# Transformer block: two gated FFNs around windowed and full causal attention

A Trainium2 kernel in raw Bass, and a series of changes to it. Each change is traced through the code, then its result is given.

SP streams 158 weight panels through four `raw` slots; ACT rounds each into `w_hi`, DVE subtracts to get `w_lo`, and PE multiplies with three matmuls per product. `hi_ready`, `lo_ready` and `panel_used` count panels, so a `raw` slot is refilled only after its panel's subtraction, and a `w_hi` or `w_lo` slot only after its last matmul. Between sections a chain per token tile runs: ACT sums squares, Pool forms the inverse RMS, DVE scales, adds the residual and normalises, and PE transposes the result back. Attention makes four passes of 16 units in which turning lags the scores by two units and the values product by three. PE, ACT and DVE share the eight PSUM banks, and only counting semaphores order their accesses across engines.

## The inputs

The reference program's inputs, by name, type and shape:

~~~text
x: float32 [1, 512, 1024]
ffn1_pre_g: float32 [1, 1024]
ffn1_w_gate: float32 [1, 1024, 2816]
ffn1_w_up: float32 [1, 1024, 2816]
ffn1_w_down: float32 [1, 2816, 1024]
ffn1_post_g: float32 [1, 1024]
mix_pre_g: float32 [1, 1024]
w_in: float32 [1, 1024, 2304]
rel_bias: float32 [32, 16]
moba_out_g: float32 [1, 512]
swa_sinks: float32 [1, 8]
swa_out_g: float32 [1, 512]
w_out: float32 [1, 1024, 1024]
mix_post_g: float32 [1, 1024]
ffn2_pre_g: float32 [1, 1024]
ffn2_w_gate: float32 [1, 1024, 2816]
ffn2_w_up: float32 [1, 1024, 2816]
ffn2_w_down: float32 [1, 2816, 1024]
ffn2_post_g: float32 [1, 1024]
~~~

## The kernel

This version passes the check below. Parts that the changes do not touch are left out, as marked.

~~~python
import math
from contextlib import ExitStack
import numpy as np
import concourse.bass as bass
from concourse import mybir
ALU = mybir.AluOpType
ACT = mybir.ActivationFunctionType
F32 = mybir.dt.float32
F32R = mybir.dt.float32r
BF16 = mybir.dt.bfloat16
P = 128
D = 1024
T = 512
F = 2816
KD = D // P
NT = T // P
NF = F // P
HD = 64
W_MOBA = 512
W_SWA = 512
BUCKETS = 32
MAX_DISTANCE = 128
WINDOW = 128
EPS = 1e-6
NEG = -1e30
BIG = 3.0e38
SCALE = HD ** -0.5
RING = 4
UP1 = 0
DOWN1 = UP1 + 2 * NF
IN = DOWN1 + NF
OUT = IN + 18
UP2 = OUT + D // P
DOWN2 = UP2 + 2 * NF
PANELS = DOWN2 + NF
LEAD = 2
PAIRS = 4
UNITS = 16
DRAIN = 3
AT_SQUARE, AT_NORMALISE, AT_TURN, AT_SPLIT = (11, 12, 13, 14), (12, 14, 15, 16), (14, 16, 17, 18), (14, 17, 18, 19)
SPLIT_AT = (1, 5, 9, 13)
LAST_SPLIT_AT = (1, 3, 5, 15)
WARM_UP = 30
TAB = 640
def bucket_ranges():
    exact = BUCKETS // 2
    def bucket(n):
        if n < exact:
            return n
        large = exact + int(np.float32(np.log(np.float32(n) / np.float32(exact)) / np.float32(math.log(MAX_DISTANCE / exact)))
                            * np.float32(BUCKETS - exact))
        return min(large, BUCKETS - 1)
    of = [bucket(n) for n in range(T)]
    return [(of.index(b), T - of[::-1].index(b)) for b in range(BUCKETS)]
def build(nc, x, ffn1_pre_g, ffn1_w_gate, ffn1_w_up, ffn1_w_down, ffn1_post_g, mix_pre_g, w_in, rel_bias,
# ... lines 56 to 58 left out
    with ctx:
        def sb(name, shape, dt=F32, scope=ctx):
            return scope.enter_context(nc.sbuf_tensor(name, shape, dt))
        def sem(name):
            return ctx.enter_context(nc.semaphore(name))
        ps = ctx.enter_context(nc.psum_tensor("ps", [P, 8, 512], F32))
# ... lines 65 to 112 left out
        PITCH = 24 * TAB
        scratch = nc.dram_tensor("bias_rows", (P * PITCH,), F32, kind="Internal").ap()
# ... lines 115 to 134 left out
        pT_in_psum, pT_by_act, pT_by_dve = sem("pT_in_psum"), sem("pT_by_act"), sem("pT_by_dve")
        pv_done, rinv_done, att_done = sem("pv_done"), sem("rinv_done"), sem("att_done")
        ssa_done, rsa_done, an_ready = sem("ssa_done"), sem("rsa_done"), sem("an_ready")
        aT_in_psum, aT_hi_ready, aT_lo_ready = sem("aT_in_psum"), sem("aT_hi_ready"), sem("aT_lo_ready")
        out_stored = sem("out_stored")
        dve_held = sem("dve_held")
        def bank2(tok):
            return ps[:, 2 * tok:2 * tok + 2, :].rearrange("p b n -> p (b n)")
        def att_cols(h):
            return slice(W_MOBA, D) if h < NT else slice(0, W_MOBA)
        def att_bank(h):
            return 1 if h < NT else 6 + h % 2
        def unit(k):
            win, e, qt = k < 8, k // 4 % 2, k % 4
            return win, e, qt, list(range(max(qt - 1, 0), qt + 1)) if win else list(range(qt + 1))
        def lagging(i, k, lag):
            return (i, k - lag) if k >= lag else (i - 1, k - lag + UNITS)
        def has_lagging(k, lag, first):
            return k - lag < UNITS and (k >= lag or not first)
        def wait_loaded(eng, c, i=0):
            n = c // RING + i + 1
            if c % RING == 0 and c >= IN:
                n = n + (c // RING + i - IN // RING if c < UP2 else UP2 // RING - 1 - IN // RING)
            eng.wait_ge(raw_loaded[c % RING], 16 * n)
        def wait_split(eng, c, i=0):
            eng.wait_ge(hi_ready, c + 4 * i + 1)
            eng.wait_ge(lo_ready, c + 4 * i + 1)
        def stationary_weights(c):
            return [w[:, c % RING, :].rearrange("p (k f) -> p k f", f=P) for w in (w_hi, w_lo)]
        block = ctx.enter_context(nc.Block())
        def hold_here(eng, counter):
            eng.sem_inc(counter, 1)
        @block.sync
        def _(sp):
            def load_x(t):
                sp.dma_start(xres[:, t, :], x[0, t * P:(t + 1) * P, :]).then_inc(x_loaded[t], 16)
            def wait_free(c, i):
                sp.wait_ge(lo_ready, c + 4 * i - RING + 1)
            def column_panel(c, i, w, col, free=True):
                if free:
                    wait_free(c, i)
                sp.dma_start(raw[:, c % RING, :].rearrange("p (k f) -> p k f", f=P),
                             w[0, :, bass.ds(col, P)].rearrange("(k p) f -> p k f", p=P)) \
                    .then_inc(raw_loaded[c % RING], 16)
            def row_panel(c, i, w, row):
                wait_free(c, i)
                parts = 2 if c % RING == 0 and IN <= c < UP2 else 1
                for n in range(parts):
                    cols = slice(n * (D // parts), (n + 1) * (D // parts))
                    sp.dma_start(raw[:, c % RING, cols], w[0, bass.ds(row, P), cols]).then_inc(raw_loaded[c % RING], 16)
            def up_panels(base, w_gate, w_up):
                if base == 0:
                    for j in range(RING):
                        load_x(j)
                        if j % 2 == 0:
                            continue
                        for p in (j - 1, j):
                            column_panel(p, 0, (w_gate, w_up)[p % 2], p // 2 * P, free=False)
                with sp.Fori(1 if base == 0 else 0, NF // 2) as i:
                    for j in range(RING):
                        column_panel(base + j, i, (w_gate, w_up)[j % 2], (2 * i + j // 2) * P)
            def down_panels(base, w):
                for d in range(2):
                    row_panel(base + d, 0, w, d * P)
                with sp.Fori(0, (NF - 2) // RING) as i:
                    for j in range(RING):
                        row_panel(base + 2 + j, i, w, (2 + 4 * i + j) * P)
# ... lines 202 to 214 left out
                for j in range(3):
                    column_panel(c + 1 + j, i, w_in, j * W_MOBA + i * P)
            for d in range(D // P):
                row_panel(OUT + d, 0, w_out, (d + W_MOBA // P) * P % D)
            up_panels(UP2, ffn2_w_gate, ffn2_w_up)
            down_panels(DOWN2, ffn2_w_down)
            for t in range(NT - 1):
                sp.wait_ge(x_ready, 2 * NT + t + 1)
                sp.dma_start(out[0, t * P:(t + 1) * P, :], xres[:, t, :]).then_inc(out_stored, 16)
            for half in range(2):
                cols = slice(D // 2 * half, D // 2 * (half + 1))
                sp.wait_ge(x_ready, 3 * NT + half)
                sp.dma_start(out[0, (NT - 1) * P:, cols], xres[:, NT - 1, cols]).then_inc(out_stored, 16)
            sp.wait_ge(out_stored, 16 * (NT + 1))
        @block.gpsimd
        def _(pool):
            def gain(dst, src, done, c0=0, n=D):
                pool.dma_start(dst[:, c0:c0 + n], src.to_broadcast([P, n])).then_inc(done, 16)
            gain(g_a, ffn1_pre_g, gain_a)
            nc.gpsimd.memset(expo[:, :], -0.5).then_inc(const_ready, 1)
            nc.gpsimd.memset(ident[:, :], 0.0).then_inc(const_ready, 1)
            pool.wait_ge(const_ready, 2)
            nc.gpsimd.affine_select(out=ident[:, :], in_=ident[:, :], compare_op=ALU.not_equal, fill=1.0, base=0,
                                    pattern=[[-1, P]], channel_multiplier=1).then_inc(ident_ready, 1)
            n_ms = [0]
            def inverse_rms(ss, ms, rs, done, scale):
                eps = EPS * (4 if scale == 4.0 / D else 1)
                nc.gpsimd.tensor_scalar(ms, ss, scale, eps, ALU.mult, ALU.add).then_inc(ms_done, 1)
                n_ms[0] += 1
                pool.wait_ge(ms_done, n_ms[0])
                nc.gpsimd.tensor_tensor(rs, ms, expo[:, 0:ms.shape[1]], ALU.pow).then_inc(done, 1)
            def pre(n):
                pool.wait_ge(ssx_done, n + 1)
                inverse_rms(ssx[:, n:n + 1], msx[:, n:n + 1], rsx[:, n:n + 1], rsx_done, 1.0 / D)
            def of_att(h):
                pool.wait_ge(ssa_done, h + 1)
                inverse_rms(ssa[:, h:h + 1], msa[:, h:h + 1], rsa[:, h:h + 1], rsa_done, 1.0 / W_MOBA)
            def post(m, scale):
                pool.wait_ge(ssy_done, m + 1)
                inverse_rms(ssy[:, m:m + 1], msy[:, m:m + 1], rsy[:, m:m + 1], rsy_done, scale)
            for t in range(NT):
# ... lines 256 to 264 left out
            pool.wait_ge(small_loaded, 48)
            nc.gpsimd.tensor_scalar(nsink[:, :], sinks[:, :], -1.0, None, ALU.mult).then_inc(nsink_ready, 1)
            for b, (first, end) in enumerate(bucket_ranges()):
                nc.gpsimd.tensor_copy(rows[:, :, T - end:T - first],
# ... lines 269 to 279 left out
            for t in range(NT):
                post(t, 4.0 / D)
                pre(4 + t)
            pool.wait_ge(branch_done, 4)
            gain(g_b, mix_post_g, gain_b)
            pool.wait_ge(xn_ready, 8)
# ... lines 286 to 303 left out
            def two_rows(offset, pitch, n):
                return skewed[:, bass.ds(offset, 2 * pitch)].rearrange("q (e r) -> q e r", e=2)[:, :, 0:n]
# ... lines 306 to 316 left out
        def _(pe):
            def three_passes(dst, a, b, start, stop):
                nc.tensor.matmul(dst, a[0], b[0], start=start, stop=False)
                nc.tensor.matmul(dst, a[0], b[1], start=False, stop=False)
                return nc.tensor.matmul(dst, a[1], b[0], start=False, stop=stop)
            def columns_product(c, bank, ks=range(KD), tokens=slice(0, T)):
                w = stationary_weights(c)
                for k in ks:
                    last = three_passes(ps[:, bank, tokens], [v[:, k, :] for v in w],
                                        [xT_hi[:, k, tokens], xT_lo[:, k, tokens]], k == 0, k == KD - 1)
                return last
            def first_panels(c, banks, n):
                for half in range(2):
                    pe.wait_ge(xT_hi_ready, 2 * (n + 2 * half + 2))
                    pe.wait_ge(xT_lo_ready, 2 * (n + 2 * half + 2))
                    for j in range(RING):
                        if half == 0:
                            wait_split(pe, c + j)
                        last = columns_product(c + j, banks[j], tokens=slice(T // 2 * half, T // 2 * (half + 1)))
                        if half == 1:
                            last.then_inc(panel_used, 1)
                        elif j in (0, 2):
                            transposes(n + 2 + j // 2)
            def up_tile(base, i, t):
                before = 0 if base == UP1 else NF
                pe.wait_ge(h_done, before + 2 * i + t - 1)
                for side in range(2):
                    wait_split(pe, base + 2 * t + side, i)
                    columns_product(base + 2 * t + side, 2 * side + t).then_inc(panel_used, 1)
            def up(base, n):
                first_panels(base, (0, 2, 1, 3), n)
                with pe.Fori(1, NF // 2) as i:
                    for t in range(2):
                        up_tile(base, i, t)
            def row_products(c, act_hi, act_lo, tok, start, stop, halves=(0, 1)):
                lhs = [act_hi[:, tok * P:(tok + 1) * P], act_lo[:, tok * P:(tok + 1) * P]]
                for half in halves:
                    cols = slice(512 * half, 512 * half + 512)
                    last = three_passes(ps[:, 2 * tok + half, :], lhs,
                                        [w_hi[:, c % RING, cols], w_lo[:, c % RING, cols]], start, stop)
                return last
            def down_panel(base, d, i=0, start=False):
# ... lines 359 to 363 left out
                for tok in (2, 3, 0, 1):
                    if start and tok == 0:
                        pe.wait_ge(h_done, NF if base == DOWN1 else 2 * NF)
                    last = row_products(c, hs_hi[:, d % RING, :], hs_lo[:, d % RING, :], tok, start, False)
                last.then_inc(panel_used, 1)
            def transposes(n):
                tok = n % NT
                pe.wait_ge(xn_ready, n + 1)
                for k in range(KD):
                    last = nc.tensor.transpose(ps[:, 2 * tok + k // 4, k % 4 * P:(k % 4 + 1) * P],
                                               xn[:, n % 2, k * P:(k + 1) * P], ident[:, :])
                last.then_inc(xT_in_psum, 1)
            def last_rows(c0, acts, chain, staged=None):
                for tok in range(NT):
                    for j in range(RING):
                        if tok == 0:
                            wait_split(pe, c0 + j)
                            if staged is not None:
                                pe.wait_ge(hs_hi_ready, staged + j + 1)
                                pe.wait_ge(hs_lo_ready, staged + j + 1)
                        a_hi, a_lo = acts(j)
                        last = row_products(c0 + j, a_hi, a_lo, tok, False, j == RING - 1)
                        if tok == NT - 1:
                            last.then_inc(panel_used, 1)
                        elif j == RING - 1:
                            last.then_inc(y_done, 1)
                        if chain is not None and tok >= 2 and j == 1:
                            transposes(chain + tok - 2)
            def down(base, chain):
                for d in range(2):
                    down_panel(base, d, start=d == 0)
                with pe.Fori(0, (NF - 2) // RING - 1) as i:
                    for j in range(RING):
                        down_panel(base, 2 + j, i)
                d0 = NF - RING
                last_rows(base + d0, lambda j: (hs_hi[:, (d0 + j) % RING, :], hs_lo[:, (d0 + j) % RING, :]), chain,
                          (0 if base == DOWN1 else NF) + d0)
            pe.wait_ge(ident_ready, 1)
            for _ in range(WARM_UP):
                nc.tensor.transpose(ps[:, 7, 0:P], ident[:, :], ident[:, :])
            for t in range(2):
                transposes(t)
            up(UP1, 0)
            down(DOWN1, 4)
            def values_to_tokens():
                for tok in range(NT):
                    last = nc.tensor.transpose(ps[:, 1, tok * P:(tok + 1) * P], vT[:, tok * P:(tok + 1) * P], ident[:, :])
                last.then_inc(turned_values, 1)
            def project(i, k, following):
                j = k // 4
                if k == 9:
                    pe.wait_ge(vT_ready, i + 2)
                    values_to_tokens()
                if j >= (4 if following else 2):
                    return
                if k == 0:
                    wait_split(pe, IN + 4, i)
                if k == 4:
                    pe.wait_ge(qm_ready, i + 1)
                    wait_split(pe, IN + 5, i)
                if k == 8:
                    pe.wait_ge(km_ready, i + 1)
                    wait_split(pe, IN + 6, i)
                if k == 12:
                    pe.wait_ge(vm_ready, i + 1)
                    wait_split(pe, IN + 7, i)
                last = columns_product(IN + 4 + j, j % 2, [2 * (k % 4), 2 * (k % 4) + 1])
                if k % 4 == 3:
                    last.then_inc(panel_used, 1)
            def scores(i, k):
                win, e, qt, kts = unit(k)
                g = UNITS * i + k
                if k == 0:
                    pe.wait_ge(qs_ready, i + 1)
                if k == 1 and isinstance(i, int) and i == 0:
                    pe.wait_ge(qm_ready, 1)
                if k == 8:
                    pe.wait_ge(km_ready, i + 1)
# ... lines 442 to 460 left out
                last.then_inc(pT_in_psum, 1)
            def values(i, k, first):
                win, e, qt, kts = unit(k)
                pe.wait_ge(pT_by_act if k % 2 == 0 else pT_by_dve, 8 * i + k // 2 + 1)
                if qt == 0 and (k >= 8 or not first):
                    pe.wait_ge(att_done, 4 * i + k // 4 - 1)
                if k == 0 and first:
                    pe.wait_ge(vs_ready, 1)
                if k == 8:
                    pe.wait_ge(vm_ready, i + 1)
                v = vs if win else vm
                for n, kt in enumerate(kts):
                    last = nc.tensor.matmul(ps[:, 6 + k // 4 % 2, qt * HD:(qt + 1) * HD], pT[:, k % 2, n * P:(n + 1) * P],
                                            v[:, kt, HD * e:HD * e + HD], start=n == 0, stop=n == len(kts) - 1)
                last.then_inc(pv_done, 1)
            first_panels(IN, (0, 1, 2, 3), 4)
            pe.wait_ge(vT_ready, 1)
            values_to_tokens()
            pe.wait_ge(ks_ready, 1)
            def att_transposes(h):
                pe.wait_ge(an_ready, h + 1)
                if h == 0:
                    pe.wait_ge(vm_ready, PAIRS)
                elif h < NT:
                    pe.wait_ge(aT_lo_ready, h)
                elif h < NT + 2:
                    pe.wait_ge(att_done, 4 * PAIRS)
                else:
                    pe.wait_ge(aT_lo_ready, h - 1)
                for n in range(4):
                    last = nc.tensor.transpose(ps[:, att_bank(h), n * P:(n + 1) * P],
                                               xn[:, h % 4 // 2, (h % 2 * 4 + n) * P:(h % 2 * 4 + n + 1) * P], ident[:, :])
                last.then_inc(aT_in_psum, 1)
            def window_rows(d, tok, halves=(0, 1)):
                k = W_MOBA // P + d
                return row_products(OUT + d, xT_hi[:, k, :], xT_lo[:, k, :], tok, d == 0, False, halves)
            def window_output(k):
                if 15 <= k < 15 + RING:
                    d = k - 15
                    if k == 15:
                        pe.wait_ge(km_ready, PAIRS)
                        pe.wait_ge(aT_hi_ready, 1)
                        pe.wait_ge(aT_lo_ready, 1)
                    wait_split(pe, OUT + d)
                    window_rows(d, 0, (0,))
                if k in AT_TURN:
                    att_transposes(AT_TURN.index(k))
            def attention(i, first, following):
                for k in range(UNITS if following else UNITS + DRAIN):
                    if k < UNITS:
                        scores(i, k)
                    if has_lagging(k, 2, first):
                        turn(*lagging(i, k, 2), first)
                    if has_lagging(k, 3, first):
                        values(*lagging(i, k, 3), first)
                    if k < UNITS:
                        project(i, k, following)
                    if not following:
                        window_output(k)
            attention(0, True, True)
            with pe.Fori(1, PAIRS - 1) as i:
                attention(i, False, True)
            attention(PAIRS - 1, False, False)
            for d in range(RING):
                for tok in (1, 2):
                    if d == 0:
                        pe.wait_ge(aT_lo_ready, tok + 1)
                    if d == 0 and tok == 1:
                        pe.wait_ge(logits_done, PAIRS * UNITS)
                    elif d == 0:
                        pe.wait_ge(pT_by_act, PAIRS * UNITS // 2)
                        pe.wait_ge(pT_by_dve, PAIRS * UNITS // 2)
                    window_rows(d, tok)
                if d == 0:
                    pe.wait_ge(aT_lo_ready, NT)
                    for row in range(RING):
                        window_rows(row, 0, (1,))
                if d in (0, 2):
                    att_transposes(NT + d)
                    att_transposes(NT + d + 1)
            for d in range(RING):
                if d == 0:
                    pe.wait_ge(aT_lo_ready, 2 * NT)
                window_rows(d, 3).then_inc(panel_used, 1)
            last_rows(OUT + RING, lambda j: (xT_hi[:, j, :], xT_lo[:, j, :]), 8)
            up(UP2, 8)
            down(DOWN2, None)
        @block.scalar
        def _(act):
            def split_hi(c, i=0, first=False):
                wait_loaded(act, c, i)
                if not first:
                    act.wait_ge(panel_used, c + 4 * i - RING + 1)
                nc.scalar.activation(w_hi[:, c % RING, :], raw[:, c % RING, :], ACT.Copy).then_inc(hi_ready, 1)
            squares = []
            def square_sum(src, dst, done, count):
                if len(squares) >= 2:
                    act.wait_ge(*squares[-2])
                nc.scalar.activation(junk[:, len(squares) % 2, 0:src.shape[1]], src, ACT.Square, accum_out=dst) \
                    .then_inc(done, 1)
                squares.append((done, count))
            def sum_y(m):
                if m % NT < NT - 1:
                    act.wait_ge(y_done, (NT - 1) * (m // NT) + m % NT + 1)
                else:
                    act.wait_ge(panel_used, (DOWN1 + NF, OUT + D // P, DOWN2 + NF)[m // NT])
                square_sum(bank2(m % NT), ssy[:, m:m + 1], ssy_done, m + 1)
            def sum_x(n, y=None):
                if y is not None:
                    act.wait_ge(x_ready, y + 1)
                square_sum(xres[:, n % NT, :], ssx[:, n:n + 1], ssx_done, n + 1)
            def turned_hi(n):
                tok = n % NT
                act.wait_ge(xT_in_psum, n + 1)
                for b in range(2):
                    nc.scalar.activation(xT_hi[:, 4 * b:4 * b + 4, tok * P:(tok + 1) * P],
                                         ps[:, 2 * tok + b, :].rearrange("p (k t) -> p k t", t=P), ACT.Copy) \
                        .then_inc(xT_hi_ready, 1)
            def silu(base, i, t):
                n = (0 if base == UP1 else NF) + 2 * i + t
                act.wait_ge(panel_used, base + 4 * i + 2 * t + 1)
                if not isinstance(i, int) or base == UP2:
                    act.wait_ge(h_done, n - 1)
                nc.scalar.activation(tmp[:, 512 * t:512 * t + 512], ps[:, t, :], ACT.Silu).then_inc(silu_done, 1)
            def up(base, down_base):
                for t in range(2):
                    split_hi(base + RING + t)
                    silu(base, 0, t)
                for d in range(2):
                    stage_hidden(down_base, d)
                with act.Fori(1, NF // 2) as i:
                    for t in range(2):
                        for side in range(2):
                            split_hi(base + 2 * t + side + LEAD, i)
                        silu(base, i, t)
            def stage_hidden(base, d, i=0):
                if d >= RING or not isinstance(i, int):
                    act.wait_ge(panel_used, base + d + 4 * i - RING + 1)
                act.wait_ge(h_done, (0 if base == DOWN1 else NF) + d + 4 * i + 1)
                nc.scalar.activation(hs_hi[:, d % RING, :], hT[:, bass.ds(d + 4 * i, 1), :].rearrange("p a t -> p (a t)"),
                                     ACT.Copy).then_inc(hs_hi_ready, 1)
            def down(base, chain):
                for d in range(2):
                    split_hi(base + d + LEAD)
                    stage_hidden(base, d + LEAD)
                with act.Fori(0, (NF - 2) // RING - 1) as i:
                    for j in range(RING):
                        split_hi(base + 2 + j + LEAD, i)
                        stage_hidden(base, 2 + j + LEAD, i)
                for d in range(NF - RING, NF - LEAD):
                    split_hi(base + d + LEAD)
                    stage_hidden(base, d + LEAD)
            def norms(m, n, following):
                sum_y(m)
                sum_x(n, m)
                sum_y(m + 1)
                turned_hi(n)
                sum_x(n + 1, m + 1)
                sum_y(m + 2)
                split_hi(following)
                turned_hi(n + 1)
                sum_x(n + 2, m + 2)
                split_hi(following + 1)
                sum_y(m + 3)
                split_hi(following + 2)
                turned_hi(n + 2)
                sum_x(n + 3, m + 3)
                split_hi(following + 3)
                turned_hi(n + 3)
# ... lines 630 to 645 left out
            norms(0, 4, IN)
            def evacuate(dst, wait, count, ready, bank, scale=1.0):
                act.wait_ge(wait, count)
                nc.scalar.activation(dst, ps[:, bank, :], ACT.Copy, scale=scale).then_inc(ready, 1)
            def project(i, k, following):
                at = SPLIT_AT if following else LAST_SPLIT_AT
                if k in at:
                    split_hi(IN + 4 + LEAD + at.index(k), i)
                if k == 4:
                    evacuate(km[:, :], panel_used, IN + 4 * i + 5, km_ready, 0)
                if k == 10:
                    evacuate(vm[:, :, :].rearrange("p t c -> p (t c)"), turned_values, i + 2, vm_ready, 1)
                if k == 12 and following:
                    evacuate(qs[:, :], panel_used, IN + 4 * i + 7, qs_ready, 0, SCALE)
            def exponent(i, k, first):
                win, e, qt, kts = unit(k)
                g = UNITS * i + k
                act.wait_ge(logits_done, g + 1)
                if k >= RING or not first:
                    act.wait_ge(pT_in_psum, g - RING + 1)
                if k % 4 == 0 and not first:
                    act.wait_ge(att_done, 4 * i + k // 4 - 3)
                if k == 0:
                    act.wait_ge(sink_ready, 3 * (i + 1))
                n = len(kts) * P
                src = s_win[:, e, k % 2, 2 * P - n:2 * P + 1] if win else s_moba[:, k % 2, 0:n]
                nc.scalar.activation(prob[:, k % RING, 0:n + win], src, ACT.Exp, scale=-1.0, bias=nmax[:, k:k + 1],
                                     accum_out=psumrow[:, k:k + 1]).then_inc(exp_done, 1)
            def evacuate_turned(i, k, first):
                if k % 2:
                    return
                n = len(unit(k)[3]) * P
                act.wait_ge(pT_in_psum, UNITS * i + k + 1)
                if k >= 2 or not first:
                    act.wait_ge(pv_done, UNITS * i + k - 1)
                nc.scalar.activation(pT[:, 0, 0:n], ps[:, 4, 0:n], ACT.Copy).then_inc(pT_by_act, 1)
            evacuate(ksT[:, :], panel_used, IN + 1, ks_ready, 0)
            split_hi(IN + 4)
            evacuate(qs[:, :], panel_used, IN + 3, qs_ready, 2, SCALE)
            split_hi(IN + 5)
            evacuate(vs[:, :, :].rearrange("p t c -> p (t c)"), turned_values, 1, vs_ready, 1)
            def sum_att(h):
                square_sum(att[:, h % NT, att_cols(h)], ssa[:, h:h + 1], ssa_done, h + 1)
            def att_hi(h):
                tok, k0 = h % NT, att_cols(h).start // P
                act.wait_ge(aT_in_psum, h + 1)
                nc.scalar.activation(xT_hi[:, k0:k0 + 4, tok * P:(tok + 1) * P],
                                     ps[:, att_bank(h), :].rearrange("p (k t) -> p k t", t=P), ACT.Copy) \
                    .then_inc(aT_hi_ready, 1)
            def window_output(k):
                if k in AT_SQUARE:
                    if k == AT_SQUARE[0]:
                        act.wait_ge(att_done, 4 * PAIRS - 2)
                    sum_att(AT_SQUARE.index(k))
                if k in AT_SPLIT:
                    att_hi(AT_SPLIT.index(k))
            def attention(i, first, following):
                for k in range(UNITS if following else UNITS + DRAIN):
                    if k < UNITS:
                        exponent(i, k, first)
                    if has_lagging(k, 2, first):
                        evacuate_turned(*lagging(i, k, 2), first)
                    if not following:
                        window_output(k)
                    if k < UNITS:
                        project(i, k, following)
            attention(0, True, True)
            with act.Fori(1, PAIRS - 1) as i:
                attention(i, False, True)
            attention(PAIRS - 1, False, False)
            att_hi(NT - 1)
            act.wait_ge(att_done, 4 * PAIRS)
# ... lines 718 to 729 left out
        def _(dve):
            def split_lo(c, i=0):
                dve.wait_ge(hi_ready, c + 4 * i + 1)
                nc.vector.tensor_tensor(w_lo[:, c % RING, :], raw[:, c % RING, :], w_hi[:, c % RING, :].bitcast(F32),
                                        ALU.subtract).then_inc(lo_ready, 1)
            def branch(m, g):
                dve.wait_ge(ssy_done, m + 1)
                if m % NT:
                    dve.wait_ge(x_ready, m)
                nc.vector.tensor_tensor(tmp[:, :], bank2(m % NT), g[:, :], ALU.mult).then_inc(branch_done, 1)
            def residual(m, cols=slice(0, D)):
                dve.wait_ge(branch_done, m + 1)
                dve.wait_ge(rsy_done, m + 1)
                nc.vector.scalar_tensor_tensor(out=xres[:, m % NT, cols], in0=tmp[:, cols], scalar=rsy[:, m:m + 1],
                                               in1=xres[:, m % NT, cols], op0=ALU.mult, op1=ALU.add).then_inc(x_ready, 1)
            def normalise(n, g):
                dve.wait_ge(rsx_done, n + 1)
                if n >= 2:
                    dve.wait_ge(xT_in_psum, n - 1)
                nc.vector.scalar_tensor_tensor(out=xn[:, n % 2, :], in0=xres[:, n % NT, :], scalar=rsx[:, n:n + 1],
                                               in1=g[:, :], op0=ALU.mult, op1=ALU.mult).then_inc(xn_ready, 1)
            def turned_lo(n):
                tok = n % NT
                for b in range(2):
                    dve.wait_ge(xT_hi_ready, 2 * n + b + 1)
                    span = (slice(None), slice(4 * b, 4 * b + 4), slice(tok * P, (tok + 1) * P))
                    nc.vector.tensor_tensor(xT_lo[span], ps[:, 2 * tok + b, :].rearrange("p (k t) -> p k t", t=P),
                                            xT_hi[span].bitcast(F32), ALU.subtract).then_inc(xT_lo_ready, 1)
            def hidden(base, i, t):
                n = (0 if base == UP1 else NF) + 2 * i + t
                dve.wait_ge(silu_done, n + 1)
                dve.wait_ge(panel_used, base + 4 * i + 2 * t + 2)
                nc.vector.tensor_tensor(hT[:, bass.ds(2 * i + t, 1), :].rearrange("p a t -> p (a t)"),
                                        ps[:, 2 + t, :], tmp[:, 512 * t:512 * t + 512], ALU.mult).then_inc(h_done, 1)
            def up(base, down_base):
                for t in range(2):
                    split_lo(base + RING + t)
                    hidden(base, 0, t)
                for d in range(2):
                    stage_hidden(down_base, d)
                with dve.Fori(1, NF // 2) as i:
                    for t in range(2):
                        for side in range(2):
                            split_lo(base + 2 * t + side + LEAD, i)
                        hidden(base, i, t)
            def stage_hidden(base, d, i=0):
                dve.wait_ge(hs_hi_ready, (0 if base == DOWN1 else NF) + d + 4 * i + 1)
                nc.vector.tensor_tensor(hs_lo[:, d % RING, :], hT[:, bass.ds(d + 4 * i, 1), :].rearrange("p a t -> p (a t)"),
                                        hs_hi[:, d % RING, :].bitcast(F32), ALU.subtract).then_inc(hs_lo_ready, 1)
            def down(base):
                for d in range(2):
                    split_lo(base + d + LEAD)
                    stage_hidden(base, d + LEAD)
                with dve.Fori(0, (NF - 2) // RING - 1) as i:
                    for j in range(RING):
                        split_lo(base + 2 + j + LEAD, i)
                        stage_hidden(base, 2 + j + LEAD, i)
                for d in range(NF - RING, NF - LEAD):
                    split_lo(base + d + LEAD)
                    stage_hidden(base, d + LEAD)
            def norms(m, n, g_post, g_pre, following):
                branch(m, g_post)
                residual(m)
                normalise(n, g_pre)
                branch(m + 1, g_post)
                residual(m + 1)
                turned_lo(n)
                normalise(n + 1, g_pre)
                branch(m + 2, g_post)
                residual(m + 2)
                split_lo(following)
                turned_lo(n + 1)
                split_lo(following + 1)
                normalise(n + 2, g_pre)
                branch(m + 3, g_post)
                residual(m + 3)
                split_lo(following + 2)
                turned_lo(n + 2)
                normalise(n + 3, g_pre)
                split_lo(following + 3)
                turned_lo(n + 3)
# ... lines 811 to 828 left out
            norms(0, 4, g_b, g_c, IN)
            def evacuate(dst, count, ready, bank, scale=1.0):
                dve.wait_ge(panel_used, count)
                nc.vector.tensor_scalar(dst, ps[:, bank, :], scale, None, ALU.mult).then_inc(ready, 1)
            def project(i, k, following):
                at = SPLIT_AT if following else LAST_SPLIT_AT
                if k in at:
                    split_lo(IN + 4 + LEAD + at.index(k), i)
                if k == 8:
                    evacuate(vT[:, :], IN + 4 * i + 6, vT_ready, 1)
            def queries(i):
                evacuate(qm[:, :], IN + 4 * i + 4, qm_ready, 1, SCALE)
# ... lines 841 to 859 left out
            def evacuate_turned(i, k, first):
                if k % 2 == 0:
                    return
                n = len(unit(k)[3]) * P
                dve.wait_ge(pT_in_psum, UNITS * i + k + 1)
                if k >= 2 or not first:
                    dve.wait_ge(pv_done, UNITS * i + k - 1)
                nc.vector.tensor_copy(pT[:, 1, 0:n], ps[:, 5, 0:n]).then_inc(pT_by_dve, 1)
            def head_done(i, h):
                g = 4 * i + h
                win, e = h < 2, h % 2
                dve.wait_ge(pv_done, 4 * (g + 1))
                dve.wait_ge(exp_done, 4 * (g + 1))
                nc.vector.reciprocal(rinv[:, 4 * h:4 * h + 4], psumrow[:, 4 * h:4 * h + 4]).then_inc(rinv_done, 1)
                dve.wait_ge(rinv_done, g + 1)
                col = W_MOBA + (i + 4 * e) * HD if win else (2 * i + e) * HD
                nc.vector.tensor_tensor(att[:, :, bass.ds(col, HD)],
                                        ps[:, 6 + e, 0:4 * HD].rearrange("p (t c) -> p t c", c=HD),
                                        rinv[:, 4 * h:4 * h + 4].rearrange("p (t a) -> p t a", a=1)
                                        .to_broadcast([P, NT, HD]), ALU.mult).then_inc(att_done, 1)
            evacuate(vT[:, :], IN + 2, vT_ready, 1)
            split_lo(IN + 4)
            evacuate(qm[:, :], IN + 4, qm_ready, 3, SCALE)
            split_lo(IN + 5)
            def normalise_att(h):
                dve.wait_ge(rsa_done, h + 1)
                if h >= NT:
                    dve.wait_ge(aT_in_psum, h - NT + 1)
                cols = att_cols(h)
                nc.vector.scalar_tensor_tensor(out=xn[:, h % 4 // 2, h % 2 * 512:(h % 2 + 1) * 512],
                                               in0=att[:, h % NT, cols], scalar=rsa[:, h:h + 1], in1=g_a[:, cols],
                                               op0=ALU.mult, op1=ALU.mult).then_inc(an_ready, 1)
            def att_lo(h):
                tok, k0 = h % NT, att_cols(h).start // P
                dve.wait_ge(aT_hi_ready, h + 1)
                span = (slice(None), slice(k0, k0 + 4), slice(tok * P, (tok + 1) * P))
                nc.vector.tensor_tensor(xT_lo[span], ps[:, att_bank(h), :].rearrange("p (k t) -> p k t", t=P),
                                        xT_hi[span].bitcast(F32), ALU.subtract).then_inc(aT_lo_ready, 1)
            def window_output(k):
                if k in AT_NORMALISE:
                    if k == AT_NORMALISE[0]:
                        dve.wait_ge(gain_a, 48)
                    normalise_att(AT_NORMALISE.index(k))
                if k in AT_SPLIT:
                    att_lo(AT_SPLIT.index(k))
            def attention(i, first, following):
                for k in range(UNITS if following else UNITS + DRAIN):
                    if k < UNITS:
                        logits(i, k, first)
                    if has_lagging(k, 2, first):
                        evacuate_turned(*lagging(i, k, 2), first)
                    if k in (7, 10, 15):
                        head_done(i, (k - 6) // 4)
                    if k == 3 and not first:
                        head_done(i - 1, 3)
                    if k == 1 and not first:
                        queries(i)
                    if not following:
                        window_output(k)
                    if k < UNITS:
                        project(i, k, following)
                if not following:
                    head_done(i, 3)
            attention(0, True, True)
            with dve.Fori(1, PAIRS - 1) as i:
                attention(i, False, True)
            attention(PAIRS - 1, False, False)
# ... lines 927 to 934 left out
            dve.wait_ge(gain_b, 32)
            dve.wait_ge(gain_c, 32)
            norms(4, 8, g_b, g_c, UP2)
            up(UP2, DOWN2)
            down(DOWN2)
            dve.wait_ge(gain_d, 16)
            for t in range(NT - 1):
                branch(8 + t, g_d)
                residual(8 + t)
            branch(8 + NT - 1, g_d)
            for half in range(2):
                residual(8 + NT - 1, slice(D // 2 * half, D // 2 * (half + 1)))
_INS = ['x', 'ffn1_pre_g', 'ffn1_w_gate', 'ffn1_w_up', 'ffn1_w_down', 'ffn1_post_g', 'mix_pre_g', 'w_in', 'rel_bias',
        'moba_out_g', 'swa_sinks', 'swa_out_g', 'w_out', 'mix_post_g', 'ffn2_pre_g', 'ffn2_w_gate', 'ffn2_w_up',
        'ffn2_w_down', 'ffn2_post_g']
_OUTS = [((1, T, D), 'float32')]
def kernel(**inputs):
    import numpy as _np
# ... lines 953 to 957 left out
    for name in _INS:
        a = _np.ascontiguousarray(inputs[name])
        arrays[f"in_{name}_dram"] = a
        args.append(nc.dram_tensor(f"in_{name}_dram", a.shape, _mybir.dt.from_np(a.dtype), kind="ExternalInput").ap())
    for i, (shape, dtype) in enumerate(_OUTS):
        dt = _mybir.dt.from_np(_np.dtype(dtype))
        args.append(nc.dram_tensor(f"out_{i}_dram", shape, dt, kind="ExternalOutput").ap())
# ... lines 965 to 969 left out
~~~

## The check

Each version is built for the chip and then run in the instruction-level simulator with its race detector on. The run must end, and the outputs must be finite and agree with the reference within bounds. A version can fail by a data race (a PSUM bank conflict among them), a semaphore race, a deadlock, NaN or inf, wrong values, a read of memory that it has not written, or a refusal by the build. The simulator fills memory that was never written with NaN and refuses most reads of bytes that still belong to an earlier tile.

## Change 1, to the kernel above

~~~diff
--- before.py
+++ after.py
@@ -38,9 +38,8 @@
 UNITS = 16
 DRAIN = 3
 AT_SQUARE, AT_NORMALISE, AT_TURN, AT_SPLIT = (11, 12, 13, 14), (12, 14, 15, 16), (14, 16, 17, 18), (14, 17, 18, 19)
-SPLIT_AT = (1, 5, 9, 13)
+SPLIT_AT = (1, 5, 9, 12)
 LAST_SPLIT_AT = (1, 3, 5, 15)
-WARM_UP = 30
 TAB = 640
 def bucket_ranges():
     exact = BUCKETS // 2
@@ -218,14 +217,10 @@
                 row_panel(OUT + d, 0, w_out, (d + W_MOBA // P) * P % D)
             up_panels(UP2, ffn2_w_gate, ffn2_w_up)
             down_panels(DOWN2, ffn2_w_down)
-            for t in range(NT - 1):
-                sp.wait_ge(x_ready, 2 * NT + t + 1)
+            for t in range(NT):
+                sp.wait_ge(x_ready, 9 + t)
                 sp.dma_start(out[0, t * P:(t + 1) * P, :], xres[:, t, :]).then_inc(out_stored, 16)
-            for half in range(2):
-                cols = slice(D // 2 * half, D // 2 * (half + 1))
-                sp.wait_ge(x_ready, 3 * NT + half)
-                sp.dma_start(out[0, (NT - 1) * P:, cols], xres[:, NT - 1, cols]).then_inc(out_stored, 16)
-            sp.wait_ge(out_stored, 16 * (NT + 1))
+            sp.wait_ge(out_stored, 16 * NT)
         @block.gpsimd
         def _(pool):
             def gain(dst, src, done, c0=0, n=D):
@@ -399,8 +394,6 @@
                 last_rows(base + d0, lambda j: (hs_hi[:, (d0 + j) % RING, :], hs_lo[:, (d0 + j) % RING, :]), chain,
                           (0 if base == DOWN1 else NF) + d0)
             pe.wait_ge(ident_ready, 1)
-            for _ in range(WARM_UP):
-                nc.tensor.transpose(ps[:, 7, 0:P], ident[:, :], ident[:, :])
             for t in range(2):
                 transposes(t)
             up(UP1, 0)
@@ -495,6 +488,8 @@
                 k = W_MOBA // P + d
                 return row_products(OUT + d, xT_hi[:, k, :], xT_lo[:, k, :], tok, d == 0, False, halves)
             def window_output(k):
+                if k in AT_TURN:
+                    att_transposes(AT_TURN.index(k))
                 if 15 <= k < 15 + RING:
                     d = k - 15
                     if k == 15:
@@ -503,8 +498,6 @@
                         pe.wait_ge(aT_lo_ready, 1)
                     wait_split(pe, OUT + d)
                     window_rows(d, 0, (0,))
-                if k in AT_TURN:
-                    att_transposes(AT_TURN.index(k))
             def attention(i, first, following):
                 for k in range(UNITS if following else UNITS + DRAIN):
                     if k < UNITS:
@@ -521,23 +514,20 @@
             with pe.Fori(1, PAIRS - 1) as i:
                 attention(i, False, True)
             attention(PAIRS - 1, False, False)
+            pe.wait_ge(aT_lo_ready, NT)
+            for d in range(RING):
+                window_rows(d, 0, (1,))
             for d in range(RING):
                 for tok in (1, 2):
-                    if d == 0:
-                        pe.wait_ge(aT_lo_ready, tok + 1)
                     if d == 0 and tok == 1:
                         pe.wait_ge(logits_done, PAIRS * UNITS)
                     elif d == 0:
                         pe.wait_ge(pT_by_act, PAIRS * UNITS // 2)
                         pe.wait_ge(pT_by_dve, PAIRS * UNITS // 2)
                     window_rows(d, tok)
-                if d == 0:
-                    pe.wait_ge(aT_lo_ready, NT)
-                    for row in range(RING):
-                        window_rows(row, 0, (1,))
-                if d in (0, 2):
-                    att_transposes(NT + d)
-                    att_transposes(NT + d + 1)
+                if d >= 1:
+                    att_transposes(NT + d - 1)
+            att_transposes(2 * NT - 1)
             for d in range(RING):
                 if d == 0:
                     pe.wait_ge(aT_lo_ready, 2 * NT)
@@ -705,10 +695,10 @@
                         exponent(i, k, first)
                     if has_lagging(k, 2, first):
                         evacuate_turned(*lagging(i, k, 2), first)
+                    if k < UNITS:
+                        project(i, k, following)
                     if not following:
                         window_output(k)
-                    if k < UNITS:
-                        project(i, k, following)
             attention(0, True, True)
             with act.Fori(1, PAIRS - 1) as i:
                 attention(i, False, True)
@@ -737,11 +727,11 @@
                 if m % NT:
                     dve.wait_ge(x_ready, m)
                 nc.vector.tensor_tensor(tmp[:, :], bank2(m % NT), g[:, :], ALU.mult).then_inc(branch_done, 1)
-            def residual(m, cols=slice(0, D)):
+            def residual(m):
                 dve.wait_ge(branch_done, m + 1)
                 dve.wait_ge(rsy_done, m + 1)
-                nc.vector.scalar_tensor_tensor(out=xres[:, m % NT, cols], in0=tmp[:, cols], scalar=rsy[:, m:m + 1],
-                                               in1=xres[:, m % NT, cols], op0=ALU.mult, op1=ALU.add).then_inc(x_ready, 1)
+                nc.vector.scalar_tensor_tensor(out=xres[:, m % NT, :], in0=tmp[:, :], scalar=rsy[:, m:m + 1],
+                                               in1=xres[:, m % NT, :], op0=ALU.mult, op1=ALU.add).then_inc(x_ready, 1)
             def normalise(n, g):
                 dve.wait_ge(rsx_done, n + 1)
                 if n >= 2:
@@ -914,10 +904,10 @@
                         head_done(i - 1, 3)
                     if k == 1 and not first:
                         queries(i)
+                    if k < UNITS:
+                        project(i, k, following)
                     if not following:
                         window_output(k)
-                    if k < UNITS:
-                        project(i, k, following)
                 if not following:
                     head_done(i, 3)
             attention(0, True, True)
@@ -938,12 +928,9 @@
             up(UP2, DOWN2)
             down(DOWN2)
             dve.wait_ge(gain_d, 16)
-            for t in range(NT - 1):
+            for t in range(NT):
                 branch(8 + t, g_d)
                 residual(8 + t)
-            branch(8 + NT - 1, g_d)
-            for half in range(2):
-                residual(8 + NT - 1, slice(D // 2 * half, D // 2 * (half + 1)))
 _INS = ['x', 'ffn1_pre_g', 'ffn1_w_gate', 'ffn1_w_up', 'ffn1_w_down', 'ffn1_post_g', 'mix_pre_g', 'w_in', 'rel_bias',
         'moba_out_g', 'swa_sinks', 'swa_out_g', 'w_out', 'mix_post_g', 'ffn2_pre_g', 'ffn2_w_gate', 'ffn2_w_up',
         'ffn2_w_down', 'ffn2_post_g']
~~~

The change drops the warm-up transposes, stores and updates the last token tile whole, shifts one SPLIT_AT entry, and reorders att_transposes, window_rows and project around the last attention pass. Two things are to be checked: whether every an_ready and aT_lo_ready wait in att_transposes is reachable in the new engine orders, and whether bank 1 has been read out before window_rows(d, 0, (1,)) writes it.

In the last pass `AT_TURN` puts `att_transposes(0)` to `(3)` at k = 14, 16, 17, 18. DVE's `normalise_att(0)` to `(3)` run at k = 12, 14, 15, 16, which supplies `an_ready` 1 to 4. `att_lo(0)`, `(1)`, `(2)` run at k = 14, 17, 18, each fed by transposes that PE issued at k = 14, 16, 17, so `aT_lo_ready` 1, 2, 3 never depends on the call that awaits it. `project` now precedes `window_output`, but the only split after k = 5 is at k = 15, and its `panel_used` count OUT was given at PE's k = 7. After attention the moved `window_rows` calls carry no increment, so calls 4 to 7 keep their order of signals.

Bank 1 is written by `att_transposes(0)` to `(3)` and read by `att_hi` and `att_lo`. `att_lo(h)` waits for `aT_hi_ready` h + 1, so `pe.wait_ge(aT_lo_ready, NT)`, directly before the loop, covers all eight reads. Row d = 0 then starts the bank, rows 1 to 3 add, and the later `att_transposes` calls, 4 to 7, use banks 6 and 7.

Verdict: it passes the check.

Result: the version passed the check.

## Change 2, on top of change 1

~~~diff
--- before.py
+++ after.py
@@ -38,7 +38,7 @@
 UNITS = 16
 DRAIN = 3
 AT_SQUARE, AT_NORMALISE, AT_TURN, AT_SPLIT = (11, 12, 13, 14), (12, 14, 15, 16), (14, 16, 17, 18), (14, 17, 18, 19)
-SPLIT_AT = (1, 5, 9, 12)
+SPLIT_AT = (1, 5, 9, 13)
 LAST_SPLIT_AT = (1, 3, 5, 15)
 TAB = 640
 def bucket_ranges():
@@ -137,6 +137,11 @@
         aT_in_psum, aT_hi_ready, aT_lo_ready = sem("aT_in_psum"), sem("aT_hi_ready"), sem("aT_lo_ready")
         out_stored = sem("out_stored")
         dve_held = sem("dve_held")
+        def wait_y(eng, m):
+            if m % NT < NT - 1:
+                eng.wait_ge(y_done, (NT - 1) * (m // NT) + m % NT + 1)
+            else:
+                eng.wait_ge(panel_used, (DOWN1 + NF, OUT + D // P, DOWN2 + NF)[m // NT])
         def bank2(tok):
             return ps[:, 2 * tok:2 * tok + 2, :].rearrange("p b n -> p (b n)")
         def att_cols(h):
@@ -382,7 +387,7 @@
                             last.then_inc(panel_used, 1)
                         elif j == RING - 1:
                             last.then_inc(y_done, 1)
-                        if chain is not None and tok >= 2 and j == 1:
+                        if chain is not None and tok >= 2 and j == 0:
                             transposes(chain + tok - 2)
             def down(base, chain):
                 for d in range(2):
@@ -457,8 +462,6 @@
                 pe.wait_ge(pT_by_act if k % 2 == 0 else pT_by_dve, 8 * i + k // 2 + 1)
                 if qt == 0 and (k >= 8 or not first):
                     pe.wait_ge(att_done, 4 * i + k // 4 - 1)
-                if k == 0 and first:
-                    pe.wait_ge(vs_ready, 1)
                 if k == 8:
                     pe.wait_ge(vm_ready, i + 1)
                 v = vs if win else vm
@@ -470,6 +473,7 @@
             pe.wait_ge(vT_ready, 1)
             values_to_tokens()
             pe.wait_ge(ks_ready, 1)
+            pe.wait_ge(vs_ready, 1)
             def att_transposes(h):
                 pe.wait_ge(an_ready, h + 1)
                 if h == 0:
@@ -671,9 +675,9 @@
                 nc.scalar.activation(pT[:, 0, 0:n], ps[:, 4, 0:n], ACT.Copy).then_inc(pT_by_act, 1)
             evacuate(ksT[:, :], panel_used, IN + 1, ks_ready, 0)
             split_hi(IN + 4)
-            evacuate(qs[:, :], panel_used, IN + 3, qs_ready, 2, SCALE)
             split_hi(IN + 5)
             evacuate(vs[:, :, :].rearrange("p t c -> p (t c)"), turned_values, 1, vs_ready, 1)
+            evacuate(qs[:, :], panel_used, IN + 3, qs_ready, 2, SCALE)
             def sum_att(h):
                 square_sum(att[:, h % NT, att_cols(h)], ssa[:, h:h + 1], ssa_done, h + 1)
             def att_hi(h):
@@ -723,7 +727,7 @@
                 nc.vector.tensor_tensor(w_lo[:, c % RING, :], raw[:, c % RING, :], w_hi[:, c % RING, :].bitcast(F32),
                                         ALU.subtract).then_inc(lo_ready, 1)
             def branch(m, g):
-                dve.wait_ge(ssy_done, m + 1)
+                wait_y(dve, m)
                 if m % NT:
                     dve.wait_ge(x_ready, m)
                 nc.vector.tensor_tensor(tmp[:, :], bank2(m % NT), g[:, :], ALU.mult).then_inc(branch_done, 1)
@@ -868,8 +872,8 @@
                                         rinv[:, 4 * h:4 * h + 4].rearrange("p (t a) -> p t a", a=1)
                                         .to_broadcast([P, NT, HD]), ALU.mult).then_inc(att_done, 1)
             evacuate(vT[:, :], IN + 2, vT_ready, 1)
+            evacuate(qm[:, :], IN + 4, qm_ready, 3, SCALE)
             split_lo(IN + 4)
-            evacuate(qm[:, :], IN + 4, qm_ready, 3, SCALE)
             split_lo(IN + 5)
             def normalise_att(h):
                 dve.wait_ge(rsa_done, h + 1)
~~~

The change gates branch on wait_y instead of ssy_done, moves chained transposes to j == 0, and reorders the evacuations of vs, qs and qm and the vs_ready wait. Two things are to be checked: whether branch and sum_y may both read bank2(m % NT) with only wait_y ordering them, and whether xn_ready can reach the count transposes awaits at j == 0.

`last_rows` raises `y_done` to 1 after token 0's fourth panel, when banks 0 and 1 hold its sum. On ACT `sum_y(0)` waits for `y_done` 1 and squares `bank2(0)`; its other wait, `squares[-2]`, is on ACT's own work. On DVE `branch(0, g_b)` now calls `wait_y(dve, m)`, again `y_done` 1, and multiplies the same `bank2(0)`; with `m % NT` zero there is no `x_ready` wait. `rsy_done`, which follows the square, is awaited only in `residual`.

One increment therefore releases both reads, over all 128 partitions of the same two banks, and neither waits for the other. PSUM – Partial Sum Buffer in the Trainium skill says ScalarE and VectorE reads of one bank and quadrant collide, reads against reads included, and that the data returned is mostly wrong, so a run on the chip would be affected too.

The second place holds: at token 2, `xn_ready` 5 stems from `y_done` 1; at token 3, `xn_ready` 6 stems from `y_done` 2, and no split stands before `normalise(5)`. The break is the unordered pair of reads at m = 0.

Verdict: it fails with a data race.

Result: the version failed with a data race.

~~~text
PsumBankConflict: PSUM bank conflict (core 0): Activation READ(ps) and the earlier DVE READ(ps) both use PSUM bank 0, partitions 0-31, and nothing orders them: the earlier instruction is DVE instruction #123 and engine Activation is only synchronized with DVE instructions through #122. Two engines may not access one 2048-byte PSUM bank within the same 32-partition quadrant at the same time, reads included and whether or not their bytes overlap (here partitions 0-127 on DVE and 0-127 on Activation): the bank is one single-ported RAM per partition and the hardware does not arbitrate. On trn2 the NEFF runs to completion and NRT reports TRAINIUM_NC_ERROR_TYPE_PSUM_COLLISION (NRT_EXEC_COMPLETED_WITH_ERR, code 1004), a colliding read can return corrupted data and a colliding Activation or DVE write is mostly dropped; measured for every pairing of a PE write, an Activation read or write and a DVE read or write in one block, clean across quadrants and across banks. Order the two with a semaphore wait, or put them on different banks. (neuron-cc's scheduler fences such pairs, in a pass concourse does not run; Tile serializes the accesses to each PSUM bank.)
[cut]
~~~

## Change 3, on top of change 1

~~~diff
--- before.py
+++ after.py
@@ -38,8 +38,8 @@
 UNITS = 16
 DRAIN = 3
 AT_SQUARE, AT_NORMALISE, AT_TURN, AT_SPLIT = (11, 12, 13, 14), (12, 14, 15, 16), (14, 16, 17, 18), (14, 17, 18, 19)
-SPLIT_AT = (1, 5, 9, 12)
-LAST_SPLIT_AT = (1, 3, 5, 15)
+SPLIT_AT = (1, 5, 9, 13)
+LAST_SPLIT_AT = (1, 3, 5, 8)
 TAB = 640
 def bucket_ranges():
     exact = BUCKETS // 2
@@ -457,8 +457,6 @@
                 pe.wait_ge(pT_by_act if k % 2 == 0 else pT_by_dve, 8 * i + k // 2 + 1)
                 if qt == 0 and (k >= 8 or not first):
                     pe.wait_ge(att_done, 4 * i + k // 4 - 1)
-                if k == 0 and first:
-                    pe.wait_ge(vs_ready, 1)
                 if k == 8:
                     pe.wait_ge(vm_ready, i + 1)
                 v = vs if win else vm
@@ -470,6 +468,7 @@
             pe.wait_ge(vT_ready, 1)
             values_to_tokens()
             pe.wait_ge(ks_ready, 1)
+            pe.wait_ge(vs_ready, 1)
             def att_transposes(h):
                 pe.wait_ge(an_ready, h + 1)
                 if h == 0:
@@ -601,16 +600,15 @@
                     split_hi(base + d + LEAD)
                     stage_hidden(base, d + LEAD)
             def norms(m, n, following):
-                sum_y(m)
-                sum_x(n, m)
-                sum_y(m + 1)
+                for t in range(2):
+                    sum_y(m + t)
+                    sum_x(n + t, m + t)
                 turned_hi(n)
-                sum_x(n + 1, m + 1)
                 sum_y(m + 2)
                 split_hi(following)
                 turned_hi(n + 1)
+                split_hi(following + 1)
                 sum_x(n + 2, m + 2)
-                split_hi(following + 1)
                 sum_y(m + 3)
                 split_hi(following + 2)
                 turned_hi(n + 2)
@@ -671,9 +669,9 @@
                 nc.scalar.activation(pT[:, 0, 0:n], ps[:, 4, 0:n], ACT.Copy).then_inc(pT_by_act, 1)
             evacuate(ksT[:, :], panel_used, IN + 1, ks_ready, 0)
             split_hi(IN + 4)
-            evacuate(qs[:, :], panel_used, IN + 3, qs_ready, 2, SCALE)
             split_hi(IN + 5)
             evacuate(vs[:, :, :].rearrange("p t c -> p (t c)"), turned_values, 1, vs_ready, 1)
+            evacuate(qs[:, :], panel_used, IN + 3, qs_ready, 2, SCALE)
             def sum_att(h):
                 square_sum(att[:, h % NT, att_cols(h)], ssa[:, h:h + 1], ssa_done, h + 1)
             def att_hi(h):
@@ -778,16 +776,14 @@
                     split_lo(base + d + LEAD)
                     stage_hidden(base, d + LEAD)
             def norms(m, n, g_post, g_pre, following):
-                branch(m, g_post)
-                residual(m)
-                normalise(n, g_pre)
-                branch(m + 1, g_post)
-                residual(m + 1)
+                for t in range(2):
+                    branch(m + t, g_post)
+                    residual(m + t)
+                    normalise(n + t, g_pre)
                 turned_lo(n)
-                normalise(n + 1, g_pre)
                 branch(m + 2, g_post)
+                split_lo(following)
                 residual(m + 2)
-                split_lo(following)
                 turned_lo(n + 1)
                 split_lo(following + 1)
                 normalise(n + 2, g_pre)
@@ -868,8 +864,8 @@
                                         rinv[:, 4 * h:4 * h + 4].rearrange("p (t a) -> p t a", a=1)
                                         .to_broadcast([P, NT, HD]), ALU.mult).then_inc(att_done, 1)
             evacuate(vT[:, :], IN + 2, vT_ready, 1)
+            evacuate(qm[:, :], IN + 4, qm_ready, 3, SCALE)
             split_lo(IN + 4)
-            evacuate(qm[:, :], IN + 4, qm_ready, 3, SCALE)
             split_lo(IN + 5)
             def normalise_att(h):
                 dve.wait_ge(rsa_done, h + 1)
~~~

The change reorders norms on both engines, moves the last entries of SPLIT_AT and LAST_SPLIT_AT, and reorders the vs, qs and qm evacuations and the vs_ready wait. Two things are to be checked: whether the split, turned_hi and turned_lo waits in norms form no cycle with last_rows, and whether the split at k == 8 overwrites its w_hi and w_lo slot only after that panel's last matmul.

`last_rows` gives `y_done` 1 and 2 before token 2, and `transposes(4)` and `(5)` need `xn_ready` 5 and 6. Both `normalise` calls now precede `turned_lo(4)` and rest on no later PE signal than `y_done` 2. With IN = 66, `split_hi(66)` and `split_hi(67)` need `panel_used` 63 and 64, given at token 3, j = 0 and 1, before `transposes(5)`. In `first_panels`, `transposes(6)` needs `normalise(6)`, hence `sum_x(6, 2)`, hence `residual(2)`. That follows `split_lo(66)`, whose `split_hi(66)` is earlier on ACT. `split_hi(68)` precedes `turned_hi(6)`, and `transposes(7)` precedes PE's wait for panel 69. No wait points forward, so there is no cycle; panel 92 repeats these offsets.

At k == 8 of the last pass the split is of panel OUT + 3 = 87, slot 3, last held by panel 83. `split_hi` waits for `panel_used` 84: 70 after `first_panels`, 82 after three passes, 84 at `project`'s k = 7, attached to panel 83's last matmul. `split_lo` waits for `hi_ready` 88, so `w_lo` is covered too.

Verdict: it passes the check.

Result: the version passed the check.

## Change 4, on top of change 3

~~~diff
--- before.py
+++ after.py
@@ -468,7 +468,6 @@
             pe.wait_ge(vT_ready, 1)
             values_to_tokens()
             pe.wait_ge(ks_ready, 1)
-            pe.wait_ge(vs_ready, 1)
             def att_transposes(h):
                 pe.wait_ge(an_ready, h + 1)
                 if h == 0:
@@ -721,15 +720,14 @@
                 nc.vector.tensor_tensor(w_lo[:, c % RING, :], raw[:, c % RING, :], w_hi[:, c % RING, :].bitcast(F32),
                                         ALU.subtract).then_inc(lo_ready, 1)
             def branch(m, g):
-                dve.wait_ge(ssy_done, m + 1)
+                dve.wait_ge(rsy_done, m + 1)
                 if m % NT:
                     dve.wait_ge(x_ready, m)
-                nc.vector.tensor_tensor(tmp[:, :], bank2(m % NT), g[:, :], ALU.mult).then_inc(branch_done, 1)
+                nc.vector.scalar_tensor_tensor(out=tmp[:, :], in0=bank2(m % NT), scalar=rsy[:, m:m + 1], in1=g[:, :],
+                                               op0=ALU.mult, op1=ALU.mult).then_inc(branch_done, 1)
             def residual(m):
                 dve.wait_ge(branch_done, m + 1)
-                dve.wait_ge(rsy_done, m + 1)
-                nc.vector.scalar_tensor_tensor(out=xres[:, m % NT, :], in0=tmp[:, :], scalar=rsy[:, m:m + 1],
-                                               in1=xres[:, m % NT, :], op0=ALU.mult, op1=ALU.add).then_inc(x_ready, 1)
+                nc.vector.tensor_tensor(xres[:, m % NT, :], xres[:, m % NT, :], tmp[:, :], ALU.add).then_inc(x_ready, 1)
             def normalise(n, g):
                 dve.wait_ge(rsx_done, n + 1)
                 if n >= 2:
~~~

The change removes the PE's vs_ready wait and moves the rsy scaling from residual into branch. Two things are to be checked: whether the remaining PE waits order the evacuation of bank 1 into vs before values reads vs and project rewrites that bank, and whether branch's rsy_done wait is reachable and covers both rsy and the finished bank2(m % NT).

ACT evacuates bank 1 into `vs` and then bank 2 into `qs`, in that order. PE's `scores(0)` waits for `qs_ready` 1 at k = 0, and the Trainium skill's PSUM – Partial Sum Buffer states that ScalarE's queue is strict FIFO, so that count also covers the earlier `vs` evacuation. `values` first reads `vs` at k = 3, and `project` first rewrites bank 1 at k = 4, with `columns_product(IN + 5)`. Both follow `scores(0)` on PE, so the `qs_ready` wait covers them.

`rsy_done` m + 1 comes from Pool's `post(m)`, which waits for `ssy_done` m + 1, raised by ACT's `sum_y(m)`, itself gated on `y_done` or `panel_used`. The count thus means the product is finished, ACT has read `bank2(m % NT)`, and column m of `rsy` is written. In the first chain `post(t + 1)` follows `pre(4 + t)`, which needs `residual(t)`; DVE issues that before `branch(t + 1)`, so no circle forms. `branch` has one PSUM tensor input, and `residual` adds `tmp` after `branch_done` m + 1.

Verdict: it passes the check.

Result: the version passed the check.

## Change 5, on top of change 1

~~~diff
--- before.py
+++ after.py
@@ -38,7 +38,7 @@
 UNITS = 16
 DRAIN = 3
 AT_SQUARE, AT_NORMALISE, AT_TURN, AT_SPLIT = (11, 12, 13, 14), (12, 14, 15, 16), (14, 16, 17, 18), (14, 17, 18, 19)
-SPLIT_AT = (1, 5, 9, 12)
+SPLIT_AT = (1, 5, 9, 13)
 LAST_SPLIT_AT = (1, 3, 5, 15)
 TAB = 640
 def bucket_ranges():
@@ -382,7 +382,7 @@
                             last.then_inc(panel_used, 1)
                         elif j == RING - 1:
                             last.then_inc(y_done, 1)
-                        if chain is not None and tok >= 2 and j == 1:
+                        if chain is not None and tok >= 2 and j == 0:
                             transposes(chain + tok - 2)
             def down(base, chain):
                 for d in range(2):
@@ -457,8 +457,6 @@
                 pe.wait_ge(pT_by_act if k % 2 == 0 else pT_by_dve, 8 * i + k // 2 + 1)
                 if qt == 0 and (k >= 8 or not first):
                     pe.wait_ge(att_done, 4 * i + k // 4 - 1)
-                if k == 0 and first:
-                    pe.wait_ge(vs_ready, 1)
                 if k == 8:
                     pe.wait_ge(vm_ready, i + 1)
                 v = vs if win else vm
@@ -470,6 +468,7 @@
             pe.wait_ge(vT_ready, 1)
             values_to_tokens()
             pe.wait_ge(ks_ready, 1)
+            pe.wait_ge(vs_ready, 1)
             def att_transposes(h):
                 pe.wait_ge(an_ready, h + 1)
                 if h == 0:
@@ -671,9 +670,9 @@
                 nc.scalar.activation(pT[:, 0, 0:n], ps[:, 4, 0:n], ACT.Copy).then_inc(pT_by_act, 1)
             evacuate(ksT[:, :], panel_used, IN + 1, ks_ready, 0)
             split_hi(IN + 4)
-            evacuate(qs[:, :], panel_used, IN + 3, qs_ready, 2, SCALE)
             split_hi(IN + 5)
             evacuate(vs[:, :, :].rearrange("p t c -> p (t c)"), turned_values, 1, vs_ready, 1)
+            evacuate(qs[:, :], panel_used, IN + 3, qs_ready, 2, SCALE)
             def sum_att(h):
                 square_sum(att[:, h % NT, att_cols(h)], ssa[:, h:h + 1], ssa_done, h + 1)
             def att_hi(h):
@@ -868,8 +867,8 @@
                                         rinv[:, 4 * h:4 * h + 4].rearrange("p (t a) -> p t a", a=1)
                                         .to_broadcast([P, NT, HD]), ALU.mult).then_inc(att_done, 1)
             evacuate(vT[:, :], IN + 2, vT_ready, 1)
+            evacuate(qm[:, :], IN + 4, qm_ready, 3, SCALE)
             split_lo(IN + 4)
-            evacuate(qm[:, :], IN + 4, qm_ready, 3, SCALE)
             split_lo(IN + 5)
             def normalise_att(h):
                 dve.wait_ge(rsa_done, h + 1)
~~~

The change moves one SPLIT_AT entry, issues the chained transposes at j == 0, moves the vs_ready wait ahead of attention, and reorders the qs, vs and qm evacuations against the splits. Two things are to be checked: whether xn_ready can reach its count with PE stopped at j == 0, and whether the waits on vT_ready, ks_ready, vs_ready and qs_ready form no cycle in the new order.

Token 0 and token 1 end with `y_done` 1 and 2. At token 2, j == 0, `transposes(4)` awaits `xn_ready` 5: `sum_y(0)`, `branch(0)`, `residual(0)`, `sum_x(4, 0)` and `normalise(4)` need only `y_done` 1 from PE's current rows. At token 3, j == 0, `transposes(5)` awaits `xn_ready` 6, which needs `y_done` 2 and, through `turned_lo(4)`, `xT_in_psum` 5 from token 2. The increment now behind this wait is j = 1's `panel_used`, IN - 2. Its consumer `split_hi(IN + 1)` stands after `sum_x(6, 2)` on ACT, so `normalise(5)` does not need it. Chain 8 repeats this with `y_done` 4 and 5.

`first_panels` ends with `panel_used` IN + 4. DVE then gives `vT_ready` 1 and PE turns the values, raising `turned_values` to 1. ACT's `ksT` needs IN + 1, its two splits IN + 1 and IN + 2, `vs` needs `turned_values` 1, and `qs` IN + 3. DVE's `qm` needs IN + 4, already given, so its splits follow. PE's waits, `ks_ready`, `vs_ready`, then `qs_ready` in `scores(0)`, match ACT's order, and no circle closes.

Verdict: it passes the check.

Result: the version passed the check.

## Change 6, on top of change 3

~~~diff
--- before.py
+++ after.py
@@ -497,6 +497,8 @@
                         pe.wait_ge(aT_lo_ready, 1)
                     wait_split(pe, OUT + d)
                     window_rows(d, 0, (0,))
+                if k in AT_TURN:
+                    att_transposes(AT_TURN.index(k))
             def attention(i, first, following):
                 for k in range(UNITS if following else UNITS + DRAIN):
                     if k < UNITS:
@@ -513,11 +515,10 @@
             with pe.Fori(1, PAIRS - 1) as i:
                 attention(i, False, True)
             attention(PAIRS - 1, False, False)
-            pe.wait_ge(aT_lo_ready, NT)
-            for d in range(RING):
-                window_rows(d, 0, (1,))
             for d in range(RING):
                 for tok in (1, 2):
+                    if d == 0:
+                        pe.wait_ge(aT_lo_ready, tok + 1)
                     if d == 0 and tok == 1:
                         pe.wait_ge(logits_done, PAIRS * UNITS)
                     elif d == 0:
@@ -721,15 +722,14 @@
                 nc.vector.tensor_tensor(w_lo[:, c % RING, :], raw[:, c % RING, :], w_hi[:, c % RING, :].bitcast(F32),
                                         ALU.subtract).then_inc(lo_ready, 1)
             def branch(m, g):
-                dve.wait_ge(ssy_done, m + 1)
+                dve.wait_ge(rsy_done, m + 1)
                 if m % NT:
                     dve.wait_ge(x_ready, m)
-                nc.vector.tensor_tensor(tmp[:, :], bank2(m % NT), g[:, :], ALU.mult).then_inc(branch_done, 1)
+                nc.vector.scalar_tensor_tensor(out=tmp[:, :], in0=bank2(m % NT), scalar=rsy[:, m:m + 1], in1=g[:, :],
+                                               op0=ALU.mult, op1=ALU.mult).then_inc(branch_done, 1)
             def residual(m):
                 dve.wait_ge(branch_done, m + 1)
-                dve.wait_ge(rsy_done, m + 1)
-                nc.vector.scalar_tensor_tensor(out=xres[:, m % NT, :], in0=tmp[:, :], scalar=rsy[:, m:m + 1],
-                                               in1=xres[:, m % NT, :], op0=ALU.mult, op1=ALU.add).then_inc(x_ready, 1)
+                nc.vector.tensor_tensor(xres[:, m % NT, :], xres[:, m % NT, :], tmp[:, :], ALU.add).then_inc(x_ready, 1)
             def normalise(n, g):
                 dve.wait_ge(rsx_done, n + 1)
                 if n >= 2:
~~~

The change edits where window_output calls att_transposes and how window_rows are issued after attention, and moves the rsy scaling into branch. Two things are to be checked: whether each att_transposes(h) runs exactly once so that aT_in_psum matches att_hi's waits, and whether all RING panels of token 0's second half are started and accumulated in bank 1 before last_rows adds to it.

`window_output` already opens with `if k in AT_TURN:` and `att_transposes(AT_TURN.index(k))`; the diff puts the same two lines after the `window_rows` block. At k = 14 neither 15 <= k nor anything else stands between them, so `att_transposes(0)` runs twice in a row. The first call's four transposes fill bank 1 and raise `aT_in_psum` to 1. ACT's `att_hi(0)` waits for a count of 1 and reads the whole of bank 1. The second call waits for `an_ready` 1 and `vm_ready` PAIRS, both already met, and writes bank 1 four more times. Nothing orders that write against the read, and per the Trainium skill, PSUM – Partial Sum Buffer, a TensorE write against a ScalarE read of one bank and quadrant is a collision with wrong data.

The second place also fails. The loop over `window_rows(d, 0, (1,))` is deleted, and the remaining calls cover token 0 only with half 0. `last_rows`, with start False, would write to bank 1 with only transposes left in it, no product started there. That comes after attention, so the race at k = 14 is met first.

Verdict: it fails with a data race.

Result: the version failed with a data race.

~~~text
PsumBankConflict: PSUM bank conflict (core 0): Activation READ(ps) and the earlier PE WRITE(ps) both use PSUM bank 1, partitions 0-31, and nothing orders them: the earlier instruction is PE instruction #2616 and engine Activation is only synchronized with PE instructions through #2612. Two engines may not access one 2048-byte PSUM bank within the same 32-partition quadrant at the same time, reads included and whether or not their bytes overlap (here partitions 0-127 on PE and 0-127 on Activation): the bank is one single-ported RAM per partition and the hardware does not arbitrate. On trn2 the NEFF runs to completion and NRT reports TRAINIUM_NC_ERROR_TYPE_PSUM_COLLISION (NRT_EXEC_COMPLETED_WITH_ERR, code 1004), a colliding read can return corrupted data and a colliding Activation or DVE write is mostly dropped; measured for every pairing of a PE write, an Activation read or write and a DVE read or write in one block, clean across quadrants and across banks. Order the two with a semaphore wait, or put them on different banks. (neuron-cc's scheduler fences such pairs, in a pass concourse does not run; Tile serializes the accesses to each PSUM bank.)
[cut]
~~~
